# A change to a kernel

A Trainium2 kernel in raw Bass. Each change is traced through the code before it is run; then its result is given, and at the end why.

## The inputs

From the reference program:

~~~python
D_MODEL = 1024
BATCH = 1
SEQ = 1024
DEPTH = 2
GRID_W = 64
CTX_LEN = 256
MIX_WIDTH = 2 * D_MODEL
S5_WIDTH = MIX_WIDTH // 2
RG_WIDTH = MIX_WIDTH - S5_WIDTH
IN_WIDTH_EVEN = 2 * S5_WIDTH + 2 * RG_WIDTH
S5_GROUP = 16
S5_GROUPS = S5_WIDTH // S5_GROUP
S5_STATE = 64
S5_CHUNK = 128
RG_HEADS = 4
RG_HEAD_DIM = RG_WIDTH // RG_HEADS
RG_C = 8.0
CONV_W = 4
ML_WIDTH = MIX_WIDTH
IN_WIDTH_ODD = 2 * ML_WIDTH
ML_HEADS = 4
ML_HEAD_DIM = ML_WIDTH // ML_HEADS
ML_QKV_BLOCK = 4
ML_CHUNK = 64
EPS = 1e-6
kernel_name = 'hybrid_s5_rglru_mlstm_prefix_dit'
~~~

The reference program's inputs, by name, type and shape:

~~~text
x: float32 [1, 1024, 1024]
c: float32 [1, 1024]
ctx: float32 [1, 256, 1024]
c_ctx: float32 [1024]
norm_g: float32 [2, 1024]
mod_w: float32 [2, 1024, 3072]
mod_b: float32 [2, 3072]
final_g: float32 [1024]
e_w_in: float32 [1, 1024, 4096]
e_w_out: float32 [1, 2048, 1024]
s5_a_re: float32 [1, 2, 64, 64]
s5_a_im: float32 [1, 2, 64, 64]
s5_log_dt: float32 [1, 2, 64]
s5_b_re: float32 [1, 2, 64, 64, 16]
s5_b_im: float32 [1, 2, 64, 64, 16]
s5_c_re: float32 [1, 2, 64, 16, 64]
s5_c_im: float32 [1, 2, 64, 16, 64]
s5_d: float32 [1, 1024]
s5_glu_w: float32 [1, 1024, 1024]
s5_glu_b: float32 [1, 1024]
rg_conv_w: float32 [1, 4, 1024]
rg_conv_b: float32 [1, 1024]
rg_wa: float32 [1, 2, 4, 256, 256]
rg_ba: float32 [1, 2, 1024]
rg_wx: float32 [1, 2, 4, 256, 256]
rg_bx: float32 [1, 2, 1024]
rg_lam: float32 [1, 2, 1024]
o_w_in: float32 [1, 1024, 4096]
o_w_out: float32 [1, 2048, 1024]
ml_conv_w: float32 [1, 4, 2048]
ml_conv_b: float32 [1, 2048]
ml_wq: float32 [1, 512, 4, 4]
ml_wk: float32 [1, 512, 4, 4]
ml_wv: float32 [1, 512, 4, 4]
ml_w_if: float32 [1, 2, 3, 2048, 8]
ml_b_if: float32 [1, 2, 8]
ml_norm_g: float32 [1, 2048]
ml_skip: float32 [1, 2048]
~~~

## The kernel

This version passes the check below. Parts that the changes do not touch are left out, as marked.

~~~python
import math
from contextlib import ExitStack
import concourse.bass as bass
import concourse.mybir as mybir
F32 = mybir.dt.float32
F32R = mybir.dt.float32r
ALU = mybir.AluOpType
ACT = mybir.ActivationFunctionType
AX = mybir.AxisListType
P = 128
BANK = 512
D = 1024
DT = D // P
CTX, LAT = 256, 1024
# ... lines 15 to 30 left out
MT = MW // P
MH, MD = 4, 512
HT_ = MD // P
NBLK = TOK // P
# ... lines 35 to 42 left out
LATE_SIGNALS = ("sums", "scale_mm", "ht1_high", "ht1_low", "w_high", "xz_split0", "xz_split1", "xz_mm0", "xz_mm1",
    "xc_in", "xm_in0", "xm_in1", "xr_stored", "xb_in", "zt_in", "out_stored0", "out_stored1",
    "rows_t", "mix", "rows_ready", "em_ready", "yr_ready", "tr_ready", "lf_abs", "lf_exp", "m_ready", "em_free", "xr_ready",
# ... lines 46 to 48 left out
DONE_SIGNALS = (("rg_gmm0", 4 * RH), ("e_mm0", NB // 2), ("e_mm1", NB // 2), ("g_ready0", NB // 2), ("g_ready1", NB // 2), ("wz_a", NB),
# ... lines 50 to 52 left out
    ("y_low", DT), ("ao_high", DT), ("ao_low", DT), ("bo_high", DT), ("bo_low", DT), ("glu_wh", DT), ("glu_wl", DT),
    ("eo_wh", MT), ("eo_wl", MT), ("xt_in0", 16), ("xt_in1", 16), ("gs_mm0", 12), ("gs_mm1", 12), ("gs_ev0", DT),
    ("gs_ev1", DT), ("gs_ev2", DT), ("gs_stored0", 64), ("gs_stored1", 64), ("glu_sz1", 4), ("xt_t", 3 * DT), ("xt_ready", 3 * DT),
    ("ss_mm0", 1), ("ht_ready", 2 * DT), ("glu_mm0", 4), ("glu_mm1", 4), ("glu_sg", DT), ("glu_ev", 2 * DT),
    ("glu_sz0", 4), ("eo_mm0", 8), ("eo_mm1", 8), ("mod0_mm0", 3), ("mod0_mm1", 2), ("mod1_mm0", 11), ("mod1_mm1", 11),
# ... lines 58 to 64 stand in the diff
    "glu_wh": ("s5_bt", 16), "glu_wl": ("s5_ct", 16), "eo_wh": ("s5_dt", 1), "eo_wl": ("s5_dar", 1), "xt_in0": ("s5_mag", 1),
    "xt_in1": ("s5_ang", 1), "gs_mm0": ("s5_sin", 1), "gs_mm1": ("lam_abs", 1), "gs_ev0": ("lam_exp", 1), "gs_ev1": ("lam_ready", 1),
    "gs_ev2": ("u_mm0", 4), "gs_stored0": ("u_mm1", 3), "gs_stored1": ("u_ev0", 4), "glu_sz1": ("u_ev1", 4),
    "y_in0": ("consts", 4), "y_in1": ("sq_ready0", DT), "y_in2": ("nt_ready0", 2 * DT), "y_in3": ("rms0", 1),
# ... lines 69 to 75 left out
def build(nc, A, out):
    with ExitStack() as ctx:
# ... lines 78 to 85 left out
        def sem(name):
            name = lineage(name)[0]
            if name not in sems:
                sems[name] = ctx.enter_context(nc.semaphore(name))
            return sems[name]
        def past(name, n):
            return sem(name), n + lineage(name)[1]
# ... lines 93 to 96 left out
        def mm(o, lhsT, rhs, k, n):
            return nc.tensor.matmul(o, lhsT, rhs, start=(k == 0), stop=(k == n - 1))
        AR0 = -(-nc.sbuf_base // 32) * 32
        AR = sb("arena", 47520)
        ps = ctx.enter_context(nc.psum_tensor("ps", [P, 8, BANK], F32))
        psf = ps[:, :, :].rearrange("p b c -> p (b c)")
        ps3 = [psf[:, 3 * s * BANK:3 * s * BANK + TOK] for s in range(2)]
        def at(o, n):
            return AR[:, o:o + n]
        HTo, XTo, WZo, YTo, RB = 0, 10240, 10240, 20480, 30848
        XT = at(XTo, DT * TOK).rearrange("p (k t) -> p k t", k=DT)
        xin = at(HTo, NBLK * D).rearrange("p (b d) -> p b d", b=NBLK)
# ... lines 109 to 117 left out
        ident = sb("ident", 128)
        ones = sb("ones", 128)
        cols = sb("const_cols", 4)
# ... lines 121 to 136 left out
        squares = at(XTo, DT * TOK).rearrange("p (s t) -> p s t", s=DT)
        sq0, sq_sum0 = at(RB + 8192, 2 * TOK).rearrange("p (s t) -> p s t", s=2), at(RB + 8192 + 2 * TOK, TOK)
        rsc0, diag0 = at(RB + 15232, NBLK), at(RB + 8192, TOK).rearrange("p (b c) -> p b c", c=P)
        ntmp = [[at(RB + 8192 + (3 + q) * TOK, TOK) for q in range(2)],
                [over(f"norm_tmp{q}", TOK, AR0 + 4 * (YTo + 5152 + q * TOK), F32)[:, :] for q in range(2)]]
        rsc, rrow = at(43584, NBLK), at(43600, CTX)
        diag = at(43968, TOK).rearrange("p (b c) -> p b c", c=P)
# ... lines 144 to 248 left out
        def parts(name, offsets):
            return [over(f"{name}_part{q}", DT * TOK, AR0 + 4 * o)[:, :].rearrange("p (k t) -> p k t", k=DT) for q, o in enumerate(offsets)]
# ... lines 251 to 254 left out
        WPs = [over(f"out_weight_parts{z}", 2048, o)[:, :].rearrange("p (q k n) -> p q k n", q=2, k=DT) for z, o in enumerate((GW0, AR0 + 4 * 44928))]
# ... lines 256 to 258 left out
        K1 = 41088
        W4 = scanP[:, 0:192].rearrange("p (m t o) -> p m t o", m=3, o=4)
        WIF = [w.rearrange("p (t d n) -> p t d n", t=MT, d=2) for w in (at(47008, 256), at(47264, 256), A12[:, :])]
        WFc = at(K1 + 960, 512).rearrange("p (t w n) -> p t w n", t=MT, w=2)
        WFs = at(K1 + 1472, 64).rearrange("p (s w n) -> p s w n", s=2, w=2)
        GQ, GN = 4, TOK // 4
        gsel = at(38816, 512).rearrange("p (g c) -> p g c", g=GQ)
# ... lines 266 to 272 stand in the diff
        mcs = at(YTo + 2572 + CV, CV)
        xco = at(YTo + 5140, 2 * TOK).rearrange("p (s t) -> p s t", s=2)
        zo = at(YTo + 2572, 2 * LAT).rearrange("p (s t) -> p s t", s=2)
        psG = psf[:, 5 * BANK:5 * BANK + TOK]
# ... lines 277 to 282 left out
        cqs = at(K1, 2 * P).rearrange("p (s c) -> p s c", s=2)
        HTs = [over(f"h_part{q}", DT * TOK, AR0 + 4 * o)[:, :].rearrange("p (k t) -> p k t", k=DT) for q, o in enumerate((HTo, XTo))]
# ... lines 285 to 288 left out
        WUs = [over(f"u_weight_parts{z}", 2048, o)[:, :].rearrange("p (q k n) -> p q k n", q=2, k=DT)
               for z, o in enumerate((AR0 + 4 * (RB + 6144), AR0 + 4 * (RB + 4096), GW0, AR0 + 4 * (XTo + 5120)))]
        wu = [WUs[m if m < 2 else 2 + m % 2] for m in range(DT)]
        WXs = [over(f"in_weight_parts{z}", 2048, o)[:, :].rearrange("p (s k n) -> p s k n", s=2, k=DT) for z, o in enumerate((GW0, AR0 + 4 * 45248))]
# ... lines 293 to 304 left out
        NPR = NBLK // 2
# ... lines 306 to 314 left out
        SLOT_AT = {x: n for n, x in enumerate(SLOTS)}
        EVICTED = {x: sum(y[0] != "s" for y in SLOTS[:n + 1]) for n, x in enumerate(SLOTS)}
# ... lines 317 to 325 left out
        YB = SM[:, 0:400].rearrange("p (d j i h) -> p d j i h", d=2, j=QB, i=NBLK)
# ... lines 327 to 345 left out
        Vs_ = [alias(f"v_part{q}", 4 * TOK, 5120 * q, F32R).rearrange("p (b e) -> p b e", b=NBLK) for q in range(2)]
# ... lines 347 to 429 left out
        def _(sp):
# ... lines 431 to 443 left out
            for m in range(2, DT):
                sp.wait_ge(*past("u_wh", m - 1))
                sp.wait_ge(*(past("u_wd", 2) if m < 4 else past("u_wl", m - 3)))
                sp.dma_start(Wv[:, m % 2], ew_in[m:m + 1].rearrange("m p k n -> p (m k) n")).then_inc(sem(f"u_w{m % 2}"), 16)
            sp.wait_ge(*past("u_mm0", 4))
            sp.wait_ge(*past("u_last", DT))
# ... lines 450 to 578 left out
            def store_mixed(i, q):
                sp.wait_ge(*past("mix", 4 * i + (q + 1)))
# ... lines 581 to 638 left out
            sp.dma_start(grow, bass.AP(g1_d.tensor, 0, [[0, P], [1, D]])).then_inc(sem("grow_in"), 16)
            sp.dma_start(fgrow, bass.AP(A["final_g"].tensor, 0, [[0, P], [1, D]])).then_inc(sem("grow_in"), 16)
# ... lines 641 to 661 left out
        def _(pe):
            pe.wait_ge(*past("rows_in", 16 * NVP))
            pe.wait_ge(*past("consts", 4))
            for v, n in enumerate((128, 104, 64)):
                nc.tensor.transpose(ps[:, 7, P * v:P * v + n], rows[0:n, v, :], ident[0:n, 0:n]).then_inc(sem("par_t"), 1)
            def modulation_rows(c, first=0, end=DT):
                n = MODC[c][1]
                if first == 0:
                    pe.wait_ge(*past("cs_ready", 1))
                    pe.wait_ge(*past(f"mod0_in{c}", 16))
                    if c >= 2:
                        pe.wait_ge(*past("mod_row", c - 1))
# ... lines 674 to 698 left out
            pe.wait_ge(*past("mod_row", 5))
# ... lines 700 to 707 left out
            last.then_inc(sem("scale0"), 1)
# ... lines 709 to 728 left out
            for m in range(2, DT):
                i, s = m // 2, m % 2
                pe.wait_ge(*past("u_wl", m - 1))
                pe.wait_ge(*past(f"u_ev{s}", i))
                for k in range(DT):
                    last = u_product(m, k)
                    if m == DT - 1:
                        last.then_inc(sem("u_last"), 1)
# ... lines 737 to 740 left out
                if m == 2:
                    pe.wait_ge(*past("s5_nat", 1))
                    nc.tensor.transpose(ps[:, 6, 0:P], nat[:, 11:13].rearrange("p v q -> p (v q)"), ident[:, :])
                    nc.tensor.transpose(ps[:, 6, P:2 * P], nat[:, 17:19].rearrange("p v q -> p (v q)"), ident[:, :]).then_inc(sem("s5_at"), 1)
# ... lines 745 to 781 left out
            with pe.Fori(0, RH) as i:
                for kind in range(2):
                    for s in range(2):
                        pe.wait_ge(*past(f"rg_w{s}", 32 * i + 16 * kind + 16))
                        pe.wait_ge(*past(f"rg_ev{s}", 6 * i + kind))
                        for t0, n in SEGS:
                            for k in range(DT):
                                last = mm(ps3[s][:, t0:t0 + n], Wv[:, s, k], HT[:, k, t0:t0 + n], k, DT)
# ... lines 790 to 792 left out
                for u in range(4):
                    d, s = u // 2, u % 2
                    for m in range(2):
                        pe.wait_ge(*past(f"rg_ev{m}", 6 * i + (2 + u)))
                        for t0, n in SEGS:
                            for k in range(2):
                                last = mm(ps3[m][:, t0:t0 + n], GWv[:, d, m, k, P * s:P * s + P], xcb[:, k, t0:t0 + n], k, 2)
# ... lines 800 to 802 left out
            def gate_rows(i, z, js):
                for j in js:
# ... lines 805 to 807 left out
                    for k in range(DT):
                        last = mm(ps[:, 4 + j, 0:n], Wv[:, z, k], HT[:, k, t0:t0 + n], k, DT)
                    last.then_inc(sem(f"gs_mm{z}"), 1)
            def outputs(i, z, s):
# ... lines 812 to 817 left out
                for g in range(GB):
                    o = ps[:, 2 * s + g // 2, NJ * (g % 2):NJ * (g % 2) + NJ]
                    mm(o, Mb[:, s, g], Fu[:, s, g], 0, 3)
                    for r in range(2):
                        last = mm(o, Fgv[s][:, g, r, 1:1 + T, :].rearrange("p k h -> p (k h)"), Zb[:, s, r, g], 1 + r, 3)
                last.then_inc(sem(f"f_mm{s}"), 1)
            def modulation_unit(n):
# ... lines 825 to 830 left out
                for g in range(MQ):
                    x = min(MN * g, w - MN)
                    last = nc.tensor.matmul(ps[32 * g:32 * g + 32, 7, o:o + MN], csw[:, k], modw1[n % 3][:, x:x + MN],
                                            start=(n % MU1 == 0), stop=(k == DT - 1), skip_group_check=True)
                last.then_inc(sem(f"mod1_mm{n % 3}"), 1)
            def modulation_columns():
                quads = ident[:, :].rearrange("p (g c) -> p g c", g=MQ)[:, :, 0:2]
                for z, x, c, n in ((0, 0, 0, 4), (0, MN, 16, 4), (1, 0, 32, 4), (1, MN, 64, 3)):
                    for t in range(2):
                        o = ps[:, 7, c:c + 4 * n].rearrange("p (g t w) -> p g t w", t=2, w=2)[:, :, t]
                        pe.wait_ge(*past("mod1_row", 2))
                        last = mm(o, mod1_rows[z][:, x + P * t:x + P * t + P], quads[:, 0:n], 0, 1)
# ... lines 843 to 855 left out
            def three_parts(o, wp, xs, k, n):
                for q, (a, b) in enumerate(PARTS):
                    for t0, w in SEGS:
                        last = mm(o[:, t0:t0 + w], wp[:, a, k], xs[b][:, k, t0:t0 + w], 3 * k + q, 3 * n)
# ... lines 860 to 864 left out
            with pe.Fori(0, DT // 2) as i:
# ... lines 866 to 873 left out
            def fold_transposes(t):
                pe.wait_ge(*past("bd_ready", t + 1))
                for m in range(3):
                    last = nc.tensor.transpose(ps[:, 6, P * m:P * m + P], BD[:, m], ident[:, :])
                last.then_inc(sem("bd_t"), 1)
            def fold_sums(t):
                pe.wait_ge(*past("bdt_ready", t + 1))
                pe.wait_ge(*past("fold_ev", t))
                mm(ps[:, 7, P:2 * P], BDT[:, 0], BDT[:, 1], 0, 1)
                for m in range(3):
# ... lines 884 to 896 stand in the diff
            mix(0, 0, 0)
            fold_transposes(0)
# ... lines 899 to 921 stand in the diff
                pe.wait_ge(*past(f"xz_split{s}", 1))
            for k in range(DT):
                pe.wait_ge(*past("ht1_low", k + 1))
                for s in range(2):
                    for q, (a, b) in enumerate(PARTS):
                        for j, (t0, n) in enumerate(XSEGS[s]):
                            last = mm(psP[s][j], WXs[s][:, a, k], HTs[b][:, k, t0:t0 + n], 3 * k + q, 3 * DT)
# ... lines 929 to 934 left out
            for g in range(GQ):
                last = nc.tensor.matmul(quarter(g), WFs[:, 0, 0], X2[:, 0, GN * g:GN * g + GN], start=True, stop=False, skip_group_check=True)
            last.then_inc(sem("gates_mm"), 1)
            def mixer_input(i, s):
# ... lines 939 to 941 left out
                for k in range(DT):
                    for q, (a, b) in enumerate(PARTS):
                        for o, (t0, n) in zip(psP[s], XSEGS[s]):
                            last = mm(o, WXs[s][:, a, k], HTs[b][:, k, t0:t0 + n], 3 * k + q, 3 * DT)
                last.then_inc(sem(f"xz_mm{s}"), 1)
            def output_gate(m):
# ... lines 948 to 958 left out
                for k in range(DT):
# ... lines 960 to 963 left out
                    for q, (a, b) in enumerate(PARTS):
                        for t0 in (0, BANK):
                            last = mm(o[:, t0:t0 + BANK], WXs[s][:, a, k], HTs[b][:, k, CTX + t0:CTX + t0 + BANK], 3 * k + q, 3 * DT)
                last.then_inc(sem(f"xz_mm{s}"), 1)
            def gate_sums(i, s):
# ... lines 969 to 971 left out
                for g in range(GQ):
                    nc.tensor.matmul(quarter(g), WFs[:, s, 0], xco[:, s, GN * g:GN * g + GN], start=False, stop=False, skip_group_check=True)
                for g in range(GQ):
                    t0 = GN * g
                    runs = [(LOFF + 1 + t0 - CTX, 0, GN)] if g else [(1, 0, CTX), (LOFF + 1, CTX, GN - CTX)]
                    for x0, o, n in runs:
                        last = nc.tensor.matmul(quarter(g)[:, o:o + n], WFs[:, s, 1], xmp[:, s, x0:x0 + n], start=False, stop=False, skip_group_check=True)
                last.then_inc(sem("gates_mm"), 1)
            def gate_rows_spread():
                pe.wait_ge(*past("gsel_ready", 1))
                pe.wait_ge(*past("gquad_ready", 1))
                for g in range(GQ):
                    t0 = GN * g
                    for c0 in range(0, TOK, BANK):
                        x0, x1 = max(t0, c0), min(t0 + GN, c0 + BANK)
                        if x0 < x1:
                            last = mm(psG[:, x0:x1], gsel[:, g], gquad[:, x0 - t0:x1 - t0], 0, 1)
# ... lines 989 to 991 left out
            with pe.Fori(1, MT // 2 - 1) as i:
# ... lines 993 to 998 left out
            for m in range(MT):
                output_gate(m)
                if m == 9:
# ... lines 1002 to 1004 left out
                    for j in range(LBLK):
                        nc.tensor.transpose(ps[:, 5, 64 * j:64 * j + 64], rA[0:64, P * j:P * j + P], ident[0:64, 0:64])
                    pe.wait_ge(*past("yr_ready", 1))
                    for b in range(NBLK):
                        nc.tensor.transpose(psf[:, 6 * BANK + 64 * b:6 * BANK + 64 * b + 64], rB[0:64, P * b:P * b + P], ident[0:64, 0:64])
                    pe.wait_ge(*past("tr_ready", 1))
                    mm(ps[:, 2, 0:40], ones[0:64, :], TR.rearrange("p d h j -> p (d h j)"), 0, 1).then_inc(sem("rows_t"), 1)
            def slot(i, *x):
                c = SLOT_AT[x]
                n, i_ = (c - NLO, i) if c >= NLO else (max(m for m in range(LO) if m % NLO == c), i - 1)
                if not (c < NLO and isinstance(i, int) and i == 0):
# ... lines 1016 to 1077 left out
            def transposed(i, q, j):
                pe.wait_ge(*past("hn_ready", 8 * i + (2 * q + j + 1)))
                if j == 1:
                    pe.wait_ge(*past("mx_ev", 8 * i + (2 * q + 1)))
                for k in range(4):
                    last = nc.tensor.transpose(ps[:, 6, P * k:P * k + P], Hb[:, j, P * k:P * k + P], ident[:, :])
                last.then_inc(sem("h_t"), 1)
            def head(i, last_head):
                value(i, 0)
                for p in range(NPR):
                    value(i, p + 1)
                    score(i, 0, p)
                    if p in (2, 4) and not (isinstance(i, int) and i == 0):
# ... lines 1091 to 1119 left out
            with pe.Fori(1, MH - 1) as i:
                head(i, False)
            head(MH - 1, True)
            def block_sums(b, k):
                pe.wait_ge(*past("mb_low", b + 1))
                for n, (x, w) in enumerate(PARTS):
                    for h in range(2):
                        nc.tensor.matmul(ps[:, 2 * (b % 4) + h], Mbs[x][b % 2][:, k], Wos[w][k][:, BANK * h:BANK * h + BANK], start=(k == 0 and n == 0), stop=False, skip_group_check=True)
            def block_residual(b):
                pe.wait_ge(*past(f"xb2_in{b % 2}", 16 * (b // 2) + 16))
                for k in range(DT):
                    last = nc.tensor.matmul(ps[:, 2 * (b % 4) + k // 4, P * (k % 4):P * (k % 4) + P], Xt2[b % 2][:, k], ident[:, :], start=False, stop=(k % 4 == 3), skip_group_check=True)
# ... lines 1132 to 1155 left out
        def _(act):
            for v, r, src in VP:
                act.dma_start(rows[r:r + src.shape[0], v, :], src).then_inc(sem("rows_in"), 16)
            act.wait_ge(*past("par_ready", 2))
# ... lines 1160 to 1165 left out
            def modulation_row(c):
                act.wait_ge(*past(f"mod0_mm{c % 2}", c // 2 + 1))
                nc.scalar.activation(mod_rows[c], ps[0:2, 4 + c % 2, 0:MODC[c][1]], ACT.Copy).then_inc(sem("mod_row"), 1)
            def norm(l):
                act.wait_ge(*past(f"ss_mm{l}", 1))
                if l == 0:
                    nc.scalar.activation(rsc0, ps[:, 6, 0:NBLK], ACT.Sqrt, bias=cols[:, 0:1], scale=1.0 / D).then_inc(sem("rms0"), 1)
# ... lines 1173 to 1180 stand in the diff
                        act.wait_ge(*past(f"nt_ready{l}", 2 * k + 2 - w))
                        o, i_ = HTs[0][:, k, t0:t0 + n], ntmp[l][k % 2][:, t0:t0 + n]
                        last = nc.scalar.activation(o, i_, ACT.Identity, bias=MODv[:, l, k, w:w + 1])
# ... lines 1184 to 1215 left out
            def u_taken(m):
                i, s = m // 2, m % 2
                act.wait_ge(*(past(f"u_mm{s}", i + 1) if m < DT - 1 else past("u_last", DT)))
# ... lines 1219 to 1233 left out
            nc.scalar.activation(nat[:, 9], nat[:, 7], ACT.Sin, scale=0.5).then_inc(sem("s5_sin"), 1)
            act.wait_ge(*past("lam_abs", 1))
            nc.scalar.activation(lt[:, 1], lt[:, 0], ACT.Exp, scale=-1.0).then_inc(sem("lam_exp"), 1)
# ... lines 1237 to 1254 left out
            def state_inputs(i, s):
                b = 2 * i + s
                act.wait_ge(*past(f"e_mm{s}", i + 1))
                act.wait_ge(*past("h_back", 5))
                act.wait_ge(*past("h_back2", 3))
# ... lines 1260 to 1267 left out
            with act.Fori(0, NB // 2 - 1) as i:
# ... lines 1269 to 1280 left out
            with act.Fori(0, RH) as i:
# ... lines 1282 to 1290 left out
                def root(u):
                    act.wait_ge(*past("rg_om", 4 * i + (u + 1)))
                    nc.scalar.activation(RT[:, u % 2], RT[:, u % 2], ACT.Sqrt).then_inc(sem("rg_sq"), 1)
                for u in range(4):
# ... lines 1295 to 1297 left out
                    for m, (dst, c0) in enumerate(((RT, C_BA), (IT, C_BX))):
                        act.wait_ge(*past(f"rg_gmm{m}", 4 * i + (u + 1)))
                        nc.scalar.activation(dst[:, s], ps3[m], ACT.Sigmoid, bias=PV[:, bass.ds(2 * i + (c0 + 8 * d + s), 1)]).then_inc(sem(f"rg_ev{m}"), 1)
# ... lines 1301 to 1303 left out
                    nc.scalar.activation(AT[:, s], RT[:, s], ACT.Exp, scale=lamc[:, bass.ds(2 * i + (8 * d + s), 1)]).then_inc(sem("rg_at"), 1)
# ... lines 1305 to 1308 left out
                    nc.scalar.activation(RT[:, s], RT[:, s], ACT.Tanh, scale=lamc[:, bass.ds(2 * i + (16 + 8 * d + s), 1)]).then_inc(sem("rg_at"), 1)
# ... lines 1310 to 1336 left out
            with act.Fori(0, 2) as i:
# ... lines 1338 to 1376 left out
            def glu_gates(i, s):
# ... lines 1378 to 1382 left out
                nc.scalar.activation(SZ, ps3[s], ACT.Sigmoid, bias=PV[:, bass.ds(t + C_GLUB, 1)]).then_inc(sem(f"glu_sz{s}"), 1)
# ... lines 1384 to 1408 left out
            def transposed(u):
                act.wait_ge(*past("bd_t", u + 1))
                nc.scalar.activation(BDT.rearrange("p m c -> p (m c)"), ps[:, 6, 0:3 * P], ACT.Copy).then_inc(sem("bdt_ready"), 1)
            def bo_high(k):
                act.wait_ge(*past(f"bo_in{k // 2}", 16))
                high(BOs[0][:, k], YF32[:, k], "bo_high")
            def square_mixed(i, s):
                act.wait_ge(*past(f"eo_ev{s}", 2 * i + (DT + 2)))
                nc.scalar.activation(squares[:, bass.ds(2 * i + s, 1)].rearrange("p k t -> p (k t)"),
                                     X2[:, bass.ds(2 * i + s, 1)].rearrange("p k t -> p (k t)"), ACT.Square).then_inc(sem("sq_ready1"), 1)
# ... lines 1419 to 1421 left out
            act.wait_ge(*past("eo_mm1", 1))
            mix_weight_high(1, 1)
            with act.Fori(1, DT // 2 - 1) as i:
                for s in range(2):
# ... lines 1426 to 1439 stand in the diff
                    act.wait_ge(*past(f"eo_mm{s}", i + (DT // 2 + 1)))
                    mix_weight_high(i + (DT // 2 + 1), s)
                    square_mixed(i, s)
# ... lines 1443 to 1463 left out
            with act.Fori(1, MT // 2) as i:
# ... lines 1465 to 1471 left out
            def high(o, x, name, scale=1.0):
                nc.scalar.activation(o, x, ACT.Copy, scale=scale).then_inc(sem(name), 1)
# ... lines 1474 to 1493 left out
            for m in range(MT):
# ... lines 1495 to 1497 left out
                if m == 0:
# ... lines 1499 to 1504 left out
                    for n, r in enumerate((rLI, rLF)):
                        nc.scalar.activation(r[0:32], psG[64 * n:64 * n + 32], ACT.Identity, bias=BI[64 * n:64 * n + 32, :])
                        for o, x in zip(natural(r, slice(32, 64)), (psG[64 * n + 32:64 * n + 64, 0:CTX], psG[64 * n + 32:64 * n + 64, CTX:TOK])):
                            last = nc.scalar.activation(o, x, ACT.Identity, bias=BI[64 * n + 32:64 * n + 64, :])
                        last.then_inc(sem("rows_ready"), 1)
                    act.wait_ge(*past("lf_abs", 1))
                    nc.scalar.activation(rA, rA, ACT.Exp, scale=-1.0).then_inc(sem("lf_exp"), 1)
                elif m == 5:
                    act.wait_ge(*past("m_ready", 1))
                    act.wait_ge(*past("em_free", 1))
                    nc.scalar.activation(rA[0:32, 0:LAT], rM[0:32, CTX:TOK], ACT.Exp, scale=-1.0)
                    nc.scalar.activation(rA[32:64, 0:LAT][:, ::-1], rM[32:64, CTX:TOK], ACT.Exp, scale=-1.0).then_inc(sem("em_ready"), 1)
# ... lines 1517 to 1525 left out
            def value_high(i, n):
                k, c = n // 3, n % 3
                bs = slice(4 * c, min(4 * c + 4, NBLK))
# ... lines 1529 to 1554 left out
            def head_out(i, q, j):
# ... lines 1556 to 1558 left out
                nc.scalar.activation(Hb[:, j], ps[:, 2 + 2 * j], ACT.Copy, scale=rden[:, j, 0:1]).then_inc(sem("hf_ready"), 1)
                if j == 1:
                    act.wait_ge(*past("mv_ready", 4 * i + (q + 1)))
                    nc.scalar.activation(mv[:, :, 1], mv[:, :, 1], ACT.Sqrt, bias=cols[:, 0:1]).then_inc(sem("sd_ready"), 1)
# ... lines 1563 to 1612 left out
            with act.Fori(1, MH - 1) as i:
# ... lines 1614 to 1618 left out
            for b in range(LBLK):
                act.wait_ge(*past("fin_mm", b + 1))
                act.wait_ge(*past(f"out_stored{b % 2}", 16 * (b // 2)))
                pb = psf[:, 2 * (b % 4) * BANK:2 * (b % 4) * BANK + D]
                nc.scalar.activation(Yo[b % 2], pb, ACT.Square, accum_out=fss[:, b % 4:b % 4 + 1]).then_inc(sem("fin_sq"), 1)
                act.wait_ge(*past("fin_sq", b + 1))
                nc.scalar.activation(fss[:, b % 4:b % 4 + 1], fss[:, b % 4:b % 4 + 1], ACT.Sqrt, bias=cols[:, 0:1], scale=1.0 / D).then_inc(sem("fin_rms"), 1)
# ... lines 1626 to 1628 left out
        def _(dve):
# ... lines 1630 to 1636 left out
            V.tensor_copy(PV[:, 0:232], ps[:, 7, 0:232]).then_inc(sem("par_ready"), 1)
            V.tensor_copy(PV[:, 256:320], ps[:, 7, 256:320]).then_inc(sem("par_ready"), 1)
# ... lines 1639 to 1653 left out
            def modulation(l):
                if l == 0:
                    dve.wait_ge(*past("mod_cols", 1))
                else:
                    dve.wait_ge(*past("mod1_cols", 1))
                    link(V.tensor_tensor(MODv[:, 0, 18:24], ps[:, 7, 64:76].rearrange("p (n w) -> p n w", w=2),
                                         PV[:, C_MODB + 18:C_MODB + 24].unsqueeze(2).to_broadcast([P, 6, 2]), ALU.add))
                nt = (18, 24)[l]
                link(V.tensor_tensor(MODv[:, l, 0:nt], ps[:, (4, 7)[l], 0:2 * nt].rearrange("p (n w) -> p n w", w=2),
                                     PV[:, C_MODB + 24 * l:C_MODB + 24 * l + nt].unsqueeze(2).to_broadcast([P, nt, 2]), ALU.add))
                link(V.scalar_tensor_tensor(out=ACv[:, l], in0=MODv[:, l, DT:2 * DT], scalar=1.0,
                                            in1=PV[:, C_NG + 8 * l:C_NG + 8 * l + 8].unsqueeze(2).to_broadcast([P, DT, 2]),
# ... lines 1666 to 1672 left out
            def norm(l):
                dve.wait_ge(*past(f"rms{l}", 1))
                if l == 0:
                    dve.wait_ge(*past("sq_sum", DT - 1))
                    link(V.reciprocal(rsc0, rsc0))
                    V.tensor_tensor(diag0, ident[:, :].unsqueeze(1).to_broadcast([P, NBLK, P]), rsc0.unsqueeze(2).to_broadcast([P, NBLK, P]), ALU.mult).then_inc(sem("diag0"), 1)
                    modulation(0)
                    for m in range(2):
                        dve.wait_ge(*past("u_wh", m + 1))
                        V.tensor_tensor(wu[m][:, 1], Wv[:, m], wu[m][:, 0].bitcast(F32), ALU.subtract).then_inc(sem("u_wd"), 1)
                    dve.wait_ge(*past("scale0", 1))
                    dve.wait_ge(*past("scale_row0", 1))
# ... lines 1685 to 1692 stand in the diff
                    if k >= 2:
                        dve.wait_ge(*past(("h_low", "ht1_low")[l], k - 1))
                    for w, (t0, n) in ((1, (0, CTX)), (0, (CTX, LAT))):
                        V.scalar_tensor_tensor(out=ntmp[l][k % 2][:, t0:t0 + n], in0=(XT, X2)[l][:, k, t0:t0 + n], scalar=ACv[:, l, k, w:w + 1],
                                               in1=scale[w], op0=ALU.mult, op1=ALU.mult).then_inc(sem(f"nt_ready{l}"), 1)
# ... lines 1698 to 1779 left out
            co = [AL[:, 2 + r:3 + r].to_broadcast([P, 2 * HC, G]) for r in range(2)]
# ... lines 1781 to 1828 left out
            for k in (0, 2, 4, 6, 7):
                dve.wait_ge(*past("u_last", k + 1))
                V.tensor_tensor(HT[:, k], HTs[0][:, k].bitcast(F32), HLOW[:, k].bitcast(F32), ALU.add).then_inc(sem("h_back"), 1)
# ... lines 1832 to 1926 left out
            with dve.Fori(0, NB // 2) as i:
# ... lines 1928 to 1956 left out
            with dve.Fori(0, DT // 2 - 1) as i:
# ... lines 1958 to 1982 left out
            def folded(t, z, n):
                dve.wait_ge(*past("fold_mm", t + 1))
                dve.wait_ge(*past(f"cq_stored{z}", 16 * n))
                V.tensor_copy(cqs[:, z], ps[:, 7, P:2 * P])
                V.tensor_copy(WFc[:, bass.ds(t, 1)].rearrange("p t w n -> p (t w n)"), ps[:, 7, 0:32]).then_inc(sem("fold_ev"), 1)
            def bo_low(k):
                dve.wait_ge(*past("bo_high", k + 1))
                low(BOs[1][:, k], YF32[:, k], BOs[0][:, k], "bo_low")
# ... lines 1991 to 1993 left out
            folded(0, 0, 0)
            weight_low("eo", 1, 3)
            with dve.Fori(1, DT // 2 - 1) as i:
                for s in range(2):
                    mixed_in(0, i, s)
# ... lines 1999 to 2012 stand in the diff
                    folded(2 * i + (DT + s - 1), 1 - s, i + (DT // 2 + s - 1))
                    weight_low("eo", s, 2 * i + (DT + s + 2))
# ... lines 2015 to 2024 stand in the diff
            for s in range(2):
                V.memset(xmp[:, s, 0:1], 0.0)
                V.memset(xmp[:, s, CTX + 1:LOFF + 1], 0.0)
# ... lines 2028 to 2030 left out
            with dve.Fori(0, MT // 2) as i:
# ... lines 2032 to 2097 left out
            idl = ident[0:64, 0:64].rearrange("p (d h) -> p d h", d=2)[:, :, 0:MH].unsqueeze(3).to_broadcast([64, 2, MH, QB])
            tbl = rC.rearrange("p (b c) -> p b c", c=QW)[:, :, QW - 1].unsqueeze(1).unsqueeze(1).to_broadcast([64, 2, MH, QB])
# ... lines 2100 to 2105 left out
            for d in range(2):
                flat = YB[:, d].rearrange("p j i h -> p (j i) h")
                for j in range(2):
                    V.tensor_copy(flat[:, j::NBLK + 2], yt[:, j::2, 32 * d:32 * d + MH])
# ... lines 2110 to 2295 left out
            def mixed(i, q, j):
# ... lines 2297 to 2301 left out
                if j == 1:
                    dve.wait_ge(*past("mx_ev", 8 * i + (2 * q + 2)))
                    V.tensor_tensor(Zt, Zt, Bt, ALU.add).then_inc(sem("mix"), 1)
# ... lines 2305 to 2315 left out
            for b in range(LBLK):
# ... lines 2317 to 2319 left out
                V.scalar_tensor_tensor(out=Yo[b % 2], in0=psf[:, 2 * (b % 4) * BANK:2 * (b % 4) * BANK + D], scalar=r, in1=fgrow, op0=ALU.mult, op1=ALU.mult).then_inc(sem("fin_y"), 1)
# ... lines 2321 to 2323 left out
        def _(pool):
            GP = nc.gpsimd
            GP.memset(ident[:, :], 0.0).then_inc(sem("consts"), 1)
            GP.memset(ones[:, :], 1.0).then_inc(sem("consts"), 1)
            GP.memset(cols[:, :], EPS).then_inc(sem("consts"), 1)
# ... lines 2329 to 2331 left out
            for m in range(2, DT):
                pool.wait_ge(*past("u_wh", m + 1))
                GP.tensor_tensor(wu[m][:, 1], Wv[:, m % 2], wu[m][:, 0].bitcast(F32), ALU.subtract).then_inc(sem("u_wl"), 1)
            for k in (1, 3, 5):
                pool.wait_ge(*past("u_last", k + 1))
                GP.tensor_tensor(HT[:, k], HTs[0][:, k].bitcast(F32), HLOW[:, k].bitcast(F32), ALU.add).then_inc(sem("h_back2"), 1)
            pool.wait_ge(*past("s5_tables", 1))
            with pool.Fori(0, NB // 2) as i:
                for s in range(2):
                    gs = bass.ds(GB * (2 * i + s), GB)
                    def pw(x):
                        return x[:, :, gs].rearrange("p k g -> p g k").unsqueeze(3).to_broadcast([P, GB, SL, HC])
                    def cc(x):
                        return x[:, :, gs].rearrange("p h g -> p g h").unsqueeze(2).to_broadcast([P, GB, SL, HC])
# ... lines 2346 to 2364 left out
            with pool.Fori(0, NJ) as i:
# ... lines 2366 to 2397 left out
            GP.memset(at(K1, 960), 0.0)
            GP.memset(at(K1 + 1472, 64), 0.0).then_inc(sem("wf_zero"), 1)
# ... lines 2400 to 2402 left out
            def block_diagonal(o, m, t):
                return GP.tensor_tensor(o.rearrange("p (b o) -> p b o", o=4), bmask, W4[:, m, bass.ds(t, 1)].to_broadcast([P, 32, 4]), ALU.mult)
# ... lines 2405 to 2410 left out
            def store_map(t, z):
                pool.wait_ge(*past("fold_ev", t + 1))
                pool.dma_start(cq_d[bass.ds(t, 1)].rearrange("o p c -> p (o c)"), cqs[:, z]).then_inc(sem(f"cq_stored{z}"), 16)
            for s in range(2):
                folding(s)
            with pool.Fori(1, 5) as i:
                for s in range(2):
                    folding(2 * i + s)
                    store_map(2 * i + (s - 2), s)
            with pool.Fori(5, MT // 2) as i:
                for s in range(2):
                    folding(2 * i + s)
                    store_map(2 * i + (s - 2), s)
                    pool.wait_ge(*past("sq_ready1", 2 * i + (s - 8)))
# ... lines 2425 to 2433 stand in the diff
                pool.wait_ge(*past("bm", 3))
                GP.tensor_tensor(WXs[s][:, 0], Wv[:, s], ones[:, :].unsqueeze(1).to_broadcast([P, DT, P]), ALU.mult).then_inc(sem("w_high"), 1)
                pool.wait_ge(*past("w_high", 2 * i + (s + 1)))
                pool.wait_ge(*past("bm", 3))
                GP.tensor_tensor(WXs[s][:, 1], Wv[:, s], WXs[s][:, 0].bitcast(F32), ALU.subtract).then_inc(sem(f"xz_split{s}"), 1)
# ... lines 2439 to 2444 stand in the diff
            pool.wait_ge(*past("x_spilled", 16))
            GP.memset(at(38816, 512), 0.0).then_inc(sem("gsel_zero"), 1)
            pool.wait_ge(*past("gsel_zero", 1))
            for g in range(GQ):
                last = GP.tensor_copy(gsel[:, g].rearrange("p (n d c) -> p d n c", n=2, d=2)[:, :, :, 0:MH],
                                      ident[:, 32 * g:32 * g + 16].rearrange("p (d n h) -> p d n h", d=2, n=2))
            last.then_inc(sem("gsel_ready"), 1)
            with pool.Fori(0, MT // 2) as i:
# ... lines 2453 to 2471 left out
            def value_weight(i, k):
# ... lines 2473 to 2475 left out
                elif not (isinstance(i, int) and i == 0):
                    pool.wait_ge(*past("lo_mm", slot_done(i - 1, "v", 3 * k + 8)))
                GP.tensor_tensor(BDv[k % 2].rearrange("p (b o) -> p b o", o=4), bmask2, W4[:, 2, bass.ds(4 * i + k, 1)].to_broadcast([P, 32, 4]), ALU.mult).then_inc(sem("bdv_ready"), 1)
            def masked(i, q):
# ... lines 2480 to 2482 left out
                if not (isinstance(i, int) and i == 0 and q < 2):
# ... lines 2484 to 2490 left out
            def sum_up(i, q):
                z = q % 2
                n = 9 * q
                for p in range(NPR):
                    a, b = PAIR_AT[q][p]
                    pool.wait_ge(*past("p_ready", 20 * i + (5 * q + p + 1)))
                    if p == 0:
                        if not (isinstance(i, int) and i == 0 and q < 2):
# ... lines 2499 to 2531 left out
            with pool.Fori(1, MH - 1) as i:
# ... lines 2533 to 2549 left out
~~~

## The check

Each version is built for the chip and then run in the instruction-level simulator with its race detector on. The run must end, and the outputs must be finite and agree with the reference within bounds. A version can fail by a data race, a semaphore race, a deadlock, NaN or inf, wrong values, a read of memory that it has not written, or a refusal by the build. The simulator fills memory that was never written with NaN and refuses most reads of bytes that still belong to an earlier tile.

## Change 1, to the kernel above

~~~diff
--- before.py
+++ after.py
@@ -58,7 +58,7 @@
     ("mod1_mm2", 10), ("f_mm0", NB // 2), ("f_mm1", NB // 2), ("x_t0", NB // 2), ("x_t1", NB // 2),
     ("x_ready0", NB // 2), ("x_ready1", NB // 2), ("v_mm0", NB // 2), ("v_mm1", NB // 2))
 MID_SIGNALS = {"h_low": ("diag0", 1), "diag_ready": ("h_low", DT), "u_wh": ("mod0_in0", 16), "scale_row0": ("mod0_in1", 16), "u_wl": ("mod_cols", 1), "u_wd": ("sq_sum", DT - 1), "u_last": ("u_wd", 2),
-    "h_back": ("mod_row", 5), "h_back2": ("par_ready", 2), "scale_row": ("scale0", 1), "sq_total": ("u_last", DT), "sq_added": ("h_back", 5), "ss_mm1": ("u_wl", DT - 2),
+    "h_back": ("mod_row", 5), "h_back2": ("par_ready", 2), "scale_row": ("scale0", 1), "ao_taken": ("u_last", DT), "sq_added": ("h_back", 5), "ss_mm1": ("u_wl", DT - 2),
     "xcv_stored0": ("mod0_in2", 16), "z_stored0": ("mod0_in3", 16), "z_stored1": ("mod0_in4", 16),
     "gs_w0": ("u_w0", 64), "gs_w1": ("u_w1", 64), "glu_g0": ("rows_in", 16 * 15), "glu_g1": ("x_in", 16 * 5), "y_high": ("par_t", 3),
     "y_low": ("csig", 1), "ao_high": ("h_back2", 3), "ao_low": ("s5_nat", 1), "bo_high": ("s5_at", 1), "bo_low": ("s5_bct", 4),
@@ -266,7 +266,7 @@
         gquad = at(39328, GN)
         bmask = at(K1 + 1984, P).rearrange("p (b o) -> p b o", o=4)
         BD = at(K1 + 2112, 384).rearrange("p (m c) -> p m c", m=3)
-        BDT = at(44480, 384).rearrange("p (m c) -> p m c", m=3)
+        BDT = at(K1 + 256, 384).rearrange("p (m c) -> p m c", m=3)
         BI = sb("gate_bias", 1)
         xmp = at(YTo, 2 * PAD).rearrange("p (s t) -> p s t", s=2)
         mcv = at(YTo + 2572, CV)
@@ -884,13 +884,15 @@
                     c = 16 * (m // 2)
                     fold = mm(ps[:, 7, c:c + 16], BDT[:, m], WIF[m][:, bass.ds(t, 1)].rearrange("p o d n -> p (o d n)"), m % 2, 2 - m // 2)
                 fold.then_inc(sem("fold_mm"), 1)
-            def mix(h, i, s):
+            def mix(h, i, s, leaving=False):
                 xs, low = ((AOs, "ao_low"), (BOs, "bo_low"))[h]
                 pe.wait_ge(*past("eo_wl", 2 * i + (DT * h + s + 1)))
                 pe.wait_ge(*past(f"eo_ev{s}", 2 * i + DT * h))
                 for k in range(DT):
                     pe.wait_ge(*past(low, k + 1))
                     last = three_parts(ps3[s], WPs[s], xs, k, DT)
+                    if leaving and k < DT - 1:
+                        last.then_inc(sem("ao_taken"), 1)
                 last.then_inc(sem(f"eo_mm{s}"), 1)
             for s in range(2):
                 pe.wait_ge(*past(f"glu_sz{s}", 4))
@@ -899,23 +901,32 @@
             mix(0, 0, 1)
             pe.wait_ge(*past("eo_ev0", 2))
             fold_sums(0)
-            for h in range(2):
-                with pe.Fori(1 - h, DT // 2) as i:
-                    for s in range(2):
-                        fold_transposes(2 * i + (DT * h + s - 1))
-                        mix(h, i, s)
-                        fold_sums(2 * i + (DT * h + s - 1))
+            def mixed_pair(h, i, leaving=False):
+                for s in range(2):
+                    fold_transposes(2 * i + (DT * h + s - 1))
+                    mix(h, i, s, leaving and s == 1)
+                    fold_sums(2 * i + (DT * h + s - 1))
+            with pe.Fori(1, DT // 2 - 1) as i:
+                mixed_pair(0, i)
+            mixed_pair(0, DT // 2 - 1, True)
+            with pe.Fori(0, DT // 2) as i:
+                mixed_pair(1, i)
             fold_transposes(MT - 1)
+            def square_sums(k):
+                for b in range(NBLK):
+                    last = nc.tensor.matmul(ps[:, 0, b:b + 1], squares[:, k, P * b:P * b + P], ones[:, 0:1],
+                                            start=(k == 0 and b == 0), stop=(k > 0), skip_group_check=True)
+                return last
+            pe.wait_ge(*past("eo_ev0", 16))
+            pe.wait_ge(*past("sq_added", DT - 2))
+            square_sums(0)
+            pe.wait_ge(*past("sq_ready1", DT))
+            square_sums(DT - 1).then_inc(sem("ss_mm1"), 1)
             fold_sums(MT - 1)
+            for n_, (b, o, n) in enumerate(((2, ps[:, 4], 4), (6, ps[:, 5], 4), (0, ps[:, 6, 0:CTX], 2))):
+                pe.wait_ge(*past("diag_ready", n_ + 1))
+                mm(o, ones[:, :], diag[:, b:b + n].rearrange("p b c -> p (b c)"), 0, 1).then_inc(sem("scale_mm"), 1)
             pe.wait_ge(*past("fold_ev", MT))
-            pe.wait_ge(*past("sq_total", 1))
-            for b in range(NBLK):
-                last = mm(ps[:, 3, b:b + 1], squares[:, DT - 1, P * b:P * b + P], ones[:, 0:1], 0, 1)
-            last.then_inc(sem("ss_mm1"), 1)
-            pe.wait_ge(*past("diag_ready", 1))
-            for b, (o, n) in ((0, (ps[:, 6, 0:CTX], 2)), (2, (ps[:, 4], 4)), (6, (ps[:, 5], 4))):
-                last = mm(o, ones[:, :], diag[:, b:b + n].rearrange("p b c -> p (b c)"), 0, 1)
-            last.then_inc(sem("scale_mm"), 1)
             pe.wait_ge(*past("rms1", 1))
             pe.wait_ge(*past("scale_row", 1))
             for s in range(2):
@@ -1173,8 +1184,8 @@
                     act.wait_ge(*past("scale0", 1))
                     nc.scalar.activation(rrow0, ps[:, 5, 0:CTX], ACT.Copy).then_inc(sem("scale_row0"), 1)
                 else:
-                    nc.scalar.activation(rsc, ps[:, 3, 0:NBLK], ACT.Sqrt, bias=cols[:, 0:1], scale=1.0 / D).then_inc(sem("rms1"), 1)
-                    act.wait_ge(*past("scale_mm", 1))
+                    nc.scalar.activation(rsc, ps[:, 0, 0:NBLK], ACT.Sqrt, bias=cols[:, 0:1], scale=1.0 / D).then_inc(sem("rms1"), 1)
+                    act.wait_ge(*past("scale_mm", 3))
                     nc.scalar.activation(rrow, ps[:, 6, 0:CTX], ACT.Copy).then_inc(sem("scale_row"), 1)
                 for k in range(DT):
                     for w, (t0, n) in ((1, (0, CTX)), (0, (CTX, LAT))):
@@ -1426,14 +1437,16 @@
                     transposed(2 * i + (s - 1))
                     act.wait_ge(*past(f"eo_mm{s}", i + 1))
                     mix_weight_high(i + 1, s)
-            for s in range(2):
-                transposed(DT - 3 + s)
+            transposed(DT - 3)
+            for s in range(2):
                 act.wait_ge(*past(f"eo_mm{s}", DT // 2))
-                if s == 1:
-                    bo_high(0)
                 mix_weight_high(DT // 2, s)
-            for k in range(1, DT):
-                bo_high(k)
+                if s == 0:
+                    transposed(DT - 2)
+                    for k in range(DT - 1):
+                        act.wait_ge(*past("ao_taken", k + 1))
+                        bo_high(k)
+            bo_high(DT - 1)
             with act.Fori(0, DT // 2 - 1) as i:
                 for s in range(2):
                     transposed(2 * i + (DT + s - 1))
@@ -1685,8 +1698,10 @@
                     scale = [psf[:, 6 * BANK:6 * BANK + LAT], rrow0]
                 else:
                     link(V.reciprocal(rsc, rsc))
-                    V.tensor_tensor(diag, ident[:, :].unsqueeze(1).to_broadcast([P, NBLK, P]), rsc.unsqueeze(2).to_broadcast([P, NBLK, P]), ALU.mult).then_inc(sem("diag_ready"), 1)
-                    dve.wait_ge(*past("scale_mm", 1))
+                    for b, n in ((2, 4), (6, 4), (0, 2)):
+                        V.tensor_tensor(diag[:, b:b + n], ident[:, :].unsqueeze(1).to_broadcast([P, n, P]), rsc[:, b:b + n].unsqueeze(2).to_broadcast([P, n, P]), ALU.mult).then_inc(sem("diag_ready"), 1)
+                    folded(MT - 1, 1, DT - 1)
+                    dve.wait_ge(*past("scale_mm", 3))
                     dve.wait_ge(*past("scale_row", 1))
                     scale = [psf[:, 4 * BANK:4 * BANK + LAT], rrow]
                 for k in range(DT):
@@ -1999,14 +2014,11 @@
                     folded(2 * i + (s - 1), 1 - s, i + (s - 1))
                     weight_low("eo", s, 2 * i + (s + 2))
             for s in range(2):
-                if s == 1:
-                    dve.wait_ge(*past("eo_mm1", DT // 2))
-                    bo_low(0)
                 mixed_in(0, DT // 2 - 1, s)
                 folded(DT - 3 + s, 1 - s, DT // 2 - 2 + s)
                 weight_low("eo", s, DT + s)
-            for k in range(1, DT):
-                bo_low(k)
+                for k in (range(DT - 1), range(DT - 1, DT))[s]:
+                    bo_low(k)
             with dve.Fori(0, DT // 2 - 1) as i:
                 for s in range(2):
                     mixed_in(1, i, s)
@@ -2015,10 +2027,6 @@
             for s in range(2):
                 mixed_in(1, DT // 2 - 1, s)
                 folded(2 * DT - 3 + s, 1 - s, DT - 2 + s)
-            folded(MT - 1, 1, DT - 1)
-            dve.wait_ge(*past("sq_ready1", DT))
-            dve.wait_ge(*past("sq_added", DT - 2))
-            V.tensor_tensor(squares[:, DT - 1], squares[:, 0], squares[:, DT - 1], ALU.add).then_inc(sem("sq_total"), 1)
             dve.wait_ge(*past("eo_ev0", 16))
             dve.wait_ge(*past("eo_ev1", 16))
             norm(1)
@@ -2425,9 +2433,6 @@
                     pool.wait_ge(*past("bm", 3))
                     GP.tensor_tensor(squares[:, 0], squares[:, 0], squares[:, bass.ds(2 * i + (s - 9), 1)].rearrange("p k t -> p (k t)"), ALU.add).then_inc(sem("sq_added"), 1)
                     pool.wait_ge(*past("sq_added", 2 * i + (s - 9)))
-            for s in range(2):
-                store_map(MT - 2 + s, s)
-            pool.wait_ge(*past("fold_ev", MT))
             def input_weight(i, s):
                 pool.wait_ge(*past(f"xz_w{s}", 16 * i + 16))
                 pool.wait_ge(*past(f"xz_mm{s}", i))
@@ -2439,6 +2444,9 @@
             for s in range(2):
                 pool.wait_ge(*past(f"eo_mm{s}", DT))
                 input_weight(0, s)
+            for s in range(2):
+                store_map(MT - 2 + s, s)
+            pool.wait_ge(*past("fold_ev", MT))
             input_weight(1, 0)
             pool.wait_ge(*past("gates_mm", 1))
             pool.wait_ge(*past("ht1_low", DT))
~~~

### Trace

1. The hunks in order:
 - `sq_total` becomes `ao_taken` on the count ("u_last", DT).
 - `BDT` moves from 44480 to K1 + 256.
 - PE: `mix` gains `leaving`, which increments `ao_taken`. The last pair of h=0 leaves its Fori. `square_sums` accumulates in bank 0. `fold_sums(MT - 1)` comes after it, and three `scale_mm` increments follow.
 - ACT: `norm(1)` reads bank 0 and waits for `scale_mm` 3. The `bo_high` order changes.
 - DVE: `diag` is built in three pieces. `folded(MT - 1, ...)` moves into `norm(1)`. The `bo_low` order changes and the `sq_total` add goes.
 - Pool: the last two `store_map` calls and the wait for `fold_ev` MT move behind both `input_weight(0, s)` calls.

2. BDT space. K1 = 41088, so `cqs` is 41088..41344 and the new BDT is 41344..41728. `WFc` begins at 42048, `bmask` at 43072, and BD is 43200..43584. `diag` is 43968..45248 and would have covered the old BDT, so the move separates them. `GP.memset(at(K1, 960), 0.0)` covers the new BDT, but Pool issues it ahead of the folding that feeds `bd_ready`, then `bd_t`, then the ACT write. Users in left-out lines cannot be settled.

3. `ao_taken` counts. Only `mixed_pair(0, 3, True)` with s=1 increments, at k=0..6, giving 7. ACT waits for k+1 = 1..7 before `bo_high(0..6)`. `bo_high(7)` follows `eo_mm1` ≥ 4. Matmuls complete in program order (Trainium skill, TensorE page), so `ao_taken` k+1 covers the reads of AO chunk k by both slots. `bo_low(k)` waits for `bo_high` k+1, which carries that order. The offsets of AOs and BOs are left out. The base is u_last + 8 and the PE makes both sets of increments, so the counts do not mix.

4. Can this order deadlock? PE `mix(0, 3, 1)` needs `eo_wl` 8. DVE's `weight_low("eo", 1, 7)` at i=2 has supplied it before `bo_low(0)` blocks. ACT makes `transposed(6)` before its first `ao_taken` wait, so `fold_sums(6)` gets `bdt_ready` 7. DVE has made `folded(5, ...)`, so it gets `fold_ev` 6. PE posts `eo_mm1` 4, and ACT and DVE go on. No cycle appears.

5. Bank 0. PE waits for `eo_ev0` 16, so slot 0's last eviction is over. `square_sums(0)` has start only at b=0, which clears bits throughout the bank. Columns 1..9 find clear bits and overwrite. `square_sums(7)` has no start, so it adds to all ten columns. This is the first-matmul-only idiom of the Trainium skill's PSUM page. `sq_added` 6 covers squares 1..6 folded into 0; `sq_ready1` 8 covers square 7. The sum is complete.

6. Scale products. `diag` blocks 2..5 go to bank 4, 6..9 to bank 5, 0..1 to bank 6, after `diag_ready` 1, 2, 3. DVE built them after `eo_ev1` 16, so banks 4 and 5 are free. `fold_sums(15)` waited for `bdt_ready` 16, so ACT has left bank 6. ACT and DVE both wait for `scale_mm` 3.

7. `folded(15, 1, 7)` in `norm(1)` waits for `fold_mm` 16 and `cq_stored1` 112. The Pool loop i=1..7 has stored t = 1, 3, ..., 13 in slot 1, seven times 16 = 112. The DVE read is in bank 7 while PE writes banks 4 to 6. PE waits for `fold_ev` 16 before its next phase. This closes.

8. Pool. Before, `pool.wait_ge(*past("fold_ev", MT))` stood ahead of `input_weight(0, s)`. Now that call waits for `eo_mm{s}` 8, `xz_w{s}` 16 and `xz_mm{s}` 0, plus `bm` 3 and its own `w_high`. What did the removed order protect? `WXs[1]` is `over(..., 2048, AR0 + 4 * 45248)`, arena columns 45248..47296. `WIF[0]` is `at(47008, 256)`, columns 47008..47264. `WIF[1]` begins at 47264. So `WXs[1]` covers all of `WIF[0]` and the first 32 columns of `WIF[1]`.

9. Which write lands there? Each part is 8 × 128 = 1024 columns. Part 0 is 45248..46272 and part 1 is 46272..47296. The write is `GP.tensor_tensor(WXs[s][:, 1], Wv[:, s], WXs[s][:, 0].bitcast(F32), ALU.subtract)` with s=1. It covers 47008..47264 from k=5, column 96, onward.

10. Who still reads WIF[0]? `fold_sums(t)` has `WIF[m][:, bass.ds(t, 1)]`, 16 columns per t. t=14 reads 47232..47248 and t=15 reads 47248..47264, both inside the write. PE order at the end is `mix(1, 3, 1)` with `eo_mm1` reaching 8, `fold_sums(14)`, `fold_transposes(15)`, the waits for `eo_ev0` 16 and `sq_added` 6, `square_sums(0)`, the wait for `sq_ready1` 8, `square_sums(7)`, then `fold_sums(15)`. Pool's release, `eo_mm1` 8, precedes both reads.

11. Could another wait order them? `sq_ready1` 8 makes PE wait for an eviction by DVE and a square by ACT, which delays the read and does not wait for Pool's weight split. No wait of Pool before the part-1 write follows `fold_mm` 15 or 16. `w_high` and `bm` 3 follow neither of those folds. `xz_w1` is a weight load whose issuing lines are left out; nothing printed ties it to folding. PE waits for `xz_split1` only after `fold_sums(15)`, so that does not order the write after the read either. The read at t=15 may meet old data, new data or a write in progress, and new data would turn the last gate weights into parts of another matrix.

12. The later `input_weight(1, 0)` stays behind `fold_ev` 16. The moved `store_map(14, 0)` and `(15, 1)` wait for `fold_ev` 15 and 16, which DVE reaches without Pool's help. Neither gives a deadlock.

13. Weighing: the bank 0 accumulation, the `ao_taken` counts for the early BO writes and the split `diag` close on the printed lines. The Pool write over `WIF[0]` has nothing ordering it with `fold_sums(15)`, and with `fold_sums(14)` only timing. The detector should report it before any comparison of values, so the forecast is a data race in SBUF. The remaining doubt is a hidden gate on the weight load.

Verdict before the run: it fails with a data race (chance of passing: 7 in 100).

### Result

The version read memory that it had not written, or went out of bounds.

~~~text
RuntimeError: Attempt to read data for sbuf tensor arena (id: 6) accessed memory that's potentially conflicting with
  - in_weight_parts1_73 (line 136, 
~~~

## Trying a fix

Steps 8 to 11 found it: `in_weight_parts1_73` is likely `WXs[1]`, and the refused `arena` read a last `WIF[0]` slice; the message is cut at "line 136". `input_weight(0, 1)` must again follow `fold_ev` MT; slot 0 shows no such overlap and stays early.

~~~diff
--- before.py
+++ after.py
@@ -2444,4 +2444,6 @@
             for s in range(2):
                 pool.wait_ge(*past(f"eo_mm{s}", DT))
+                if s == 1:
+                    pool.wait_ge(*past("fold_ev", MT))
                 input_weight(0, s)
             for s in range(2):
~~~

`fold_ev` 16 follows `fold_mm` 16, which follows every read of `WIF[0]`, so the split can no longer land early. DVE needs only `cq_stored1` 112 for that fold, already supplied by Pool's loop, and PE asks for `xz_split1` later, so no cycle arises. The remaining doubt is a second fault, such as a left-out user of the new `BDT` columns or a count behind `scale_mm`. A pass is likely. Chance of passing: 85 in 100.

The patched version passed the check.

The pass confirms that ordering `input_weight(0, 1)` behind the folds is enough here; it was not run on a chip. It cures the fault with more order than needed: "must again follow `fold_ev` MT" is too strong, since part 1 alone overlaps and `fold_mm` 16 ends the reads. Slot 1's early start is given up. That slot 0 "shows no such overlap" rests on `GW0`, the offset of `WXs[0]`, which is in left-out lines; the pass supports it, but the printed code does not show it. The cut message does not show which `arena` read was refused. "DVE needs only `cq_stored1` 112" is false: `folded` also waits for `fold_mm` 16, and in `norm(1)` it stands behind the wait for `rms1`.

## Why change 1 failed

The check's own rule decides: most reads of bytes now owned by another tensor are refused, as this `arena` read was. Before the change, `pool.wait_ge(*past("fold_ev", MT))` stood ahead of both `input_weight(0, s)` calls, and DVE posts that count only after `fold_mm` 16. A chip could be harmed too: the Trainium skill's "Trainium Architecture — The Big Picture" calls unsynchronised access to the same memory a real hazard, and the fold would multiply by pieces of another weight.

The trace in hindsight. Steps 8 to 11 reached the right bytes and the missing order; the false step is 13: "The detector should report it before any comparison of values, so the forecast is a data race in SBUF." It assumed that the race report comes first. In step 12, "without Pool's help" is false too: `folded` waits for Pool's `cq_stored` counts, and the square sums ahead of `fold_sums(15)` wait for Pool's `sq_added` 6. Pool supplies these before the moved calls, so the step's conclusion of no deadlock stands.

Step 10 had evidence against this: PE goes through three waits and the square sums before `fold_sums(15)`, while none of Pool's printed waits before the write is tied to those folds. Step 11 says that the read is delayed, but does not conclude that the write probably comes first. `WXs` is made by `over(...)` as a tensor of its own, and `WIF[0]` is read through `AR`. The stated check refuses most reads of bytes that belong to another tile, and that refusal was never weighed as an outcome.

To carry over. When a wait no longer stands ahead of a write to an overlaid tensor, compute the overlap with every view still to be read. Where they overlap and nothing else orders the read before the write, the version is at fault whichever comes first. If the read comes after the write, the check may report another tensor's bytes rather than a race.
